# A change to a kernel

A Trainium2 kernel in Tile. Each change is traced through the code before it is run; then its result is given, and at the end why.

## The inputs

From the reference program:

~~~python
D_MODEL = 1024
BATCH = 1
SEQ = 4096
DEPTH = 1
D_MIX = D_MODEL
HEAD_DIM = 64
N_HEADS = 8
N_KV_HEADS = 2
Q_PER_KV = N_HEADS // N_KV_HEADS
D_ATTN = N_HEADS * HEAD_DIM
D_KV = N_KV_HEADS * HEAD_DIM
WINDOW = 128
BLOCK = 128
N_GM_GROUPS = 8
GM_GROUP_DIM = 64
D_GM = N_GM_GROUPS * GM_GROUP_DIM
CHUNK = 128
D_IN = D_ATTN + 2 * D_KV + D_ATTN + 3 * D_GM
EPS = 1e-6
NEG_INF = -1e30
kernel_name = "hymba_style_bidir_attn_gmlp_hybrid"
_first_inputs = setup_inputs
_narrow_inputs = setup_inputs
_drawn_inputs = setup_inputs
def setup_inputs(seed: int = 0) -> dict:
    key = jax.random.key(seed)
    ks = jax.random.split(key, 12)
    f32 = jnp.float32
    x = jax.random.normal(ks[0], (BATCH, SEQ, D_MODEL), f32)
    c = jax.random.normal(ks[1], (BATCH, D_MODEL), f32)
    w_ada = jax.random.normal(ks[2], (DEPTH, D_MODEL, 3 * D_MODEL), f32) * D_MODEL ** -0.5
    b_ada = jax.random.normal(ks[3], (DEPTH, 3 * D_MODEL), f32) * 0.02
    norm_gain = 1.0 + 0.01 * jax.random.normal(ks[4], (DEPTH, D_MODEL), f32)
    w_in = jax.random.normal(ks[5], (DEPTH, D_MODEL, D_IN), f32) * D_MODEL ** -0.5
    q_gain = 1.0 + 0.01 * jax.random.normal(ks[6], (DEPTH, HEAD_DIM), f32)
    k_gain = 1.0 + 0.01 * jax.random.normal(ks[7], (DEPTH, HEAD_DIM), f32)
    sink = jax.random.normal(ks[8], (DEPTH, N_HEADS), f32) * 0.5
    w_s = jax.random.normal(ks[9], (DEPTH, N_GM_GROUPS, CHUNK, CHUNK), f32) * (0.5 * CHUNK ** -0.5)
    b_s = 1.0 + 0.01 * jax.random.normal(ks[10], (DEPTH, N_GM_GROUPS, CHUNK), f32)
    w_out = jax.random.normal(ks[11], (DEPTH, D_MIX, D_MODEL), f32) * D_MIX ** -0.5
    return {"x": x, "c": c, "w_ada": w_ada, "b_ada": b_ada, "norm_gain": norm_gain,
            "w_in": w_in, "q_gain": q_gain, "k_gain": k_gain, "sink": sink,
            "w_s": w_s, "b_s": b_s, "w_out": w_out}
def setup_inputs(seed=0):
    import zlib
    import numpy as np
    out = dict(_first_inputs(seed))
    spreads = {}
    factors = {'norm_gain': 8.0, 'q_gain': 8.0, 'k_gain': 8.0, 'sink': 8.0, 'b_s': 8.0}
    for name, (base, spread) in spreads.items():
        noise = np.random.default_rng([zlib.crc32(name.encode()), seed]).standard_normal(out[name].shape)
        drawn = base * np.exp(spread * noise) if base else spread * noise
        out[name] = __import__('jax').numpy.asarray(drawn.astype(out[name].dtype))
    for name, factor in factors.items():
        out[name] = (out[name] * factor).astype(out[name].dtype)
    return out
def setup_inputs(seed=0):
    out = dict(_narrow_inputs(seed))
    wider = {'norm_gain': 3.51, 'q_gain': 6.61, 'k_gain': 7.17, 'b_s': 6.65}
    for name, times in wider.items():
        mean = out[name].mean()
        out[name] = (mean + times * (out[name] - mean)).astype(out[name].dtype)
    return out
def setup_inputs(seed=0):
    import zlib
    import numpy as np
    out = dict(_drawn_inputs(seed))
    spreads = {}
    factors = {}
    for name, (base, spread) in spreads.items():
        noise = np.random.default_rng([zlib.crc32(name.encode()), seed]).standard_normal(out[name].shape)
        drawn = base * np.exp(spread * noise) if base else spread * noise
        out[name] = __import__('jax').numpy.asarray(drawn.astype(out[name].dtype))
    for name, factor in factors.items():
        out[name] = (out[name] * factor).astype(out[name].dtype)
    return out
~~~

## The kernel

This version passes the check below. Parts that the changes do not touch are left out, as marked.

~~~python
import math
from contextlib import ExitStack
import concourse.bass as bass
import concourse.tile as tile
from concourse import mybir
from concourse.masks import make_identity
F32 = mybir.dt.float32
F32R = mybir.dt.float32r
AF = mybir.ActivationFunctionType
ALU = mybir.AluOpType
AX = mybir.AxisListType
PSUM = bass.MemoryType.PSUM
DRAM = bass.MemoryType.DRAM
P = 128
S = 4096
D = 1024
KC = D // P
NB = S // P
NH = 8
NKV = 2
QPK = NH // NKV
HD = 64
NG = 8
DA = NH * HD
DKV = NKV * HD
DG = NG * HD
C1 = 2 * DA + 2 * DKV
C2 = 3 * DG
EPS = 1e-6
MASKED = -1e34
TUNE = dict(pin0=4, pin1=4, pinx=1, pinb=1, sqb=2, gfb=3, pk=3, pq=0, pg=0, bg0=4, vm=[[], ["v0", "v1", "v2", "v3",
            "v4"], ["v5", "v6", "v7"]], wv0=0.145, wvd=0.15, vx=0.2,
            silu=0.45, ksplit=2, sb=["q1", "g0", "g1", "q0", "q2", "g2"], ch0=28, load=0.02, split=0.0,
            stats=0.525, bg=0.1, qk0=0.08, qkd=0.035, pt0=0.485, ptd=0.0715, pvlag=0.31, trg=0.5,
            fin=0.99, trk=0.93, trq=0.9, order="kqg", unch=0, hp2=30, hpx=0, qeng="V")
def body(tc, x, xT, c, cT, w_adaT, b_adaT, w_gate, b_gate, ngT, w_in, q_gain, k_gain, sink, wsT, bsT, w_out, out):
    nc = tc.nc
    V, A, G, T = nc.vector, nc.scalar, nc.gpsimd, nc.tensor
# ... lines 39 to 45 stand in the diff
    chained = [False]
    def pe(ins):
        if chained[0]:
            tc.keep_in_program_order(ins)
    def mm(ps, lhsT, rhs, start, stop):
        pe(T.matmul(ps, lhsT, rhs, start=start, stop=stop))
    def tr(ps, src):
        pe(T.transpose(ps, src, ident))
    def flat(t):
        return t.rearrange("p a b -> p (a b)")
    ident = const.tile([P, P], F32, name="ident")
    ones = const.tile([P, P], F32, name="ones")
    mhalf = const.tile([P, 16], F32, name="mhalf")
    rstd = const.tile([P, NB], F32, name="rstd")
    gcol = const.tile([P, KC], F32, name="gcol")
# ... lines 61 to 66 left out
    def rsqrt_mean(dst, src, n, width):
        V.tensor_scalar(dst, src, 1.0 / n, EPS, ALU.mult, ALU.add)
        G.tensor_tensor(dst, dst, mhalf[:, :width], ALU.pow)
    def proj_ops(ps, n, xh, xl, wh, wl, c0, first=True, last=True):
        def one(k, j):
            l, r = ((xh, wh), (xh, wl), (xl, wh))[j]
            mm(ps[:, :n], l[k] if isinstance(l, list) else l[:, k], r[k][:, c0 : c0 + n], first and k == 0 and j == 0, last and k == KC - 1 and j == 2)
        return [[(lambda k=k, j=j: one(k, j)) for j in range(3)] for k in range(KC)]
    def split_x(pool, xr, b, eng, bufs=2, pin=False):
        xh = pool.tile([P, KC, P], F32R, tag="xh", name=f"xh{b}", bufs=bufs)
        xl = pool.tile([P, KC, P], F32R, tag="xl", name=f"xl{b}", bufs=bufs)
        A.copy(xh, xr)
        ins = eng.tensor_tensor(xl, xr, xh.bitcast(F32), ALU.subtract)
        if pin:
            tc.keep_in_program_order(ins)
        return xh, xl
    def load_xT(pool, b, bufs=2, tail=False):
# ... lines 84 to 86 left out
    ps_mm, ps_s, ps_t, ps_o = (
        ctx.enter_context(tc.tile_pool(name=f"ps_{t}", bufs=2, space=PSUM)) for t in ("mm", "s", "t", "o")
# ... lines 89 to 96 left out
    base = ctx.enter_context(tc.tile_pool(name="base", bufs=1))
    right = ExitStack()
    wr = right.enter_context(tc.tile_pool(name="w1", bufs=1, side="right"))
    CA = DA + 2 * DKV
    w1h, w1l, wgh, wgl = [], [], [], []
    for k in range(KC):
        w1h.append(wr.tile([P, CA], F32R, name=f"w1h{k}"))
        w1l.append(wr.tile([P, CA], F32R, name=f"w1l{k}"))
    for k in range(KC):
        wgh.append(base.tile([P, DA], F32R, tag=f"h{k}", name=f"wgh{k}"))
        wgl.append(base.tile([P, DA], F32R, tag=f"l{k}", name=f"wgl{k}"))
    bias1 = base.tile([P, C1], F32, tag="bias1", name="bias1")
    ap = base
# ... lines 110 to 112 left out
    kgain = cp.tile([P, HD], F32, name="kgain")
# ... lines 114 to 116 left out
    for j in range(NKV):
        G.memset(kT[j][1][HD:].bitcast(F32), 0.0)
# ... lines 119 to 125 left out
    def load_tok(b, pool=None):
        d = blk[b]
        xt = (pool or ap).tile([P, D], F32, tag="xtok", name=f"xtok{b}", bufs=1)
        ins = nc.sync.dma_start(xt, x[b * P : (b + 1) * P])
        if b >= NS and TUNE["pinx"]:
            tc.keep_in_program_order(ins)
        d["xt"] = xt
    def stats1(b):
        xt = blk[b]["xt"]
        A.activation(xt, xt, AF.Square, accum_out=rstd[:, b : b + 1])
        rsqrt_mean(rstd[:, b : b + 1], rstd[:, b : b + 1], D, 1)
    def split1(b):
        blk[b]["xh"], blk[b]["xl"] = split_x(ap, blk[b]["xr"], b, G, pin=TUNE["pin0"] <= b <= TUNE["pin1"])
    def post(b, n, ps):
        {"k": post_kv, "q": post_q, "g": post_g}[n](b, ps)
    def main1(b, n, ps, done):
# ... lines 142 to 146 left out
        fs = [f for kk in proj_ops(ps, w, blk[b]["xh"], blk[b]["xl"], wh, wl, c0) for f in kk]
# ... lines 148 to 151 left out
    def mains1(i):
        parts = []
        if NS <= i < NB:
            parts = [(i, n) for n in TUNE["order"]]
        if i == NB - 1:
            parts.remove((i, "g"))
        if i == NB:
            parts = [(NB - 1, "g")]
        if i >= NB:
            parts += [(f, "f") for f in TUNE["vm"][i - NB]]
# ... lines 162 to 169 left out
    NC = 4
    NF = 8
    xs, w2, vfs = {}, {}, {}
    raws2, n_split = {}, {"x": 0, "v": 0}
    fill = [f for part in TUNE["vm"] for f in part]
    last_use = {int(f[1]): n for n, f in enumerate(fill)}
    def load_v(b):
        if b < NF:
            raws2[b] = load_xT(base, b, tail=True)
    def split_v(b):
        while n_split["x"] < NF and (n_split["x"] < 2 or last_use[n_split["x"] - 2] < b):
            n = n_split["x"]
            xs[n] = split_x(base, raws2[n], f"{n}v", G)
            n_split["x"] += 1
            load_v(n + 2)
    def split_wf(upto):
        while n_split["v"] < min(upto, KC // 2):
            n_split["v"] += 1
            split_w2(n_split["v"] - 1)
    def evac_v(b, ps):
# ... lines 190 to 202 stand in the diff
        box = {}
        def start():
            split_v(fill.index(f))
            split_wf(KC)
            box["f"] = [q for kk in proj_ops(ps, DG, *xs[b], *w2["v"], 0) for q in kk]
        def end():
            evac_v(b, ps)
            split_v(fill.index(f) + 1)
        ops = [(0, start)] + [(216, lambda n=n: box["f"][n]()) for n in range(3 * KC)]
        return ops + [(0, end)]
    with tc.tile_pool(name="start", bufs=1) as st:
        scb = st.tile([P, D], F32, name="scb")
        qgain = st.tile([P, HD], F32, name="qgain")
        make_identity(nc, ident)
        V.memset(ones, 1.0)
        V.memset(mhalf, -0.5)
        for h in range(NH):
            G.memset(pow2[:, h : h + 1], float(2 ** (h + 1)))
        G.memset(pow2[:, NH:], 1.0)
        nc.sync.dma_start(scb, c.to_broadcast([P, D]))
        A.activation(scb, scb, AF.Silu)
        nc.sync.dma_start(scolg, cT)
        A.activation(scolg, scolg, AF.Silu)
# ... lines 226 to 228 left out
        def ada_col(part, k, dst):
            w = st.tile([P, D], F32, tag="wada", name=f"wada{part}_{k}", bufs=4)
            r0 = part * D + k * P
# ... lines 232 to 242 left out
        def start_x(b):
            blk[b] = {}
            if b < 2:
                blk[b]["xh"], blk[b]["xl"] = split_x(base, xr0 if b == 0 else load_xT(base, b), b, V if b == 0 else G)
            else:
                xh, xl = [], []
                for i in range(2):
                    t = [base.tile([P, KC // 2, P], (F32, F32R, F32R)[j], tag=("ph", "ph", "pl")[j], name=f"x2{i}{j}", bufs=4)
                         for j in range(3)]
                    nc.sync.dma_start(t[0], xT[b][:, i * KC // 2 : (i + 1) * KC // 2])
                    A.copy(t[1], t[0])
                    G.tensor_tensor(t[2], t[0], t[1].bitcast(F32), ALU.subtract)
                    xh += [t[1][:, k] for k in range(KC // 2)]
                    xl += [t[2][:, k] for k in range(KC // 2)]
                blk[b]["xh"], blk[b]["xl"] = xh, xl
            blk[b]["ops"] = [
                proj_ops(pss[b, n], w, blk[b]["xh"], blk[b]["xl"], wh, wl, c0, n != "k" or b != 1, n != "k" or b != 0)
# ... lines 260 to 262 left out
        def masks():
            tmp = st.tile([P, D], F32, tag="xtok", name="tmp", bufs=1)
            jmp, tmpd = tmp[:, :P], tmp[:, P : 4 * P].rearrange("p (r i) -> p r i", r=3)
            G.iota(jmp, pattern=[[1, P]], base=0, channel_multiplier=-1, allow_small_or_imprecise_dtypes=True)
            tc.keep_in_program_order(V.tensor_scalar_add(tmpd[:, 0], jmp, -128.0))
            G.affine_select(out=tmpd[:, 0], in_=tmpd[:, 0], compare_op=ALU.is_ge, fill=MASKED, base=0,
                            pattern=[[1, P]], channel_multiplier=-1)
            tc.keep_in_program_order(V.tensor_scalar_mul(tmpd[:, 1], jmp, -1.0))
            tc.keep_in_program_order(V.tensor_tensor(tmpd[:, 1], tmpd[:, 1], jmp, ALU.min))
            tc.keep_in_program_order(V.tensor_scalar(tmpd[:, 2], jmp, -1.0, -128.0, ALU.mult, ALU.add))
            G.affine_select(out=tmpd[:, 2], in_=tmpd[:, 2], compare_op=ALU.is_ge, fill=MASKED, base=0,
# ... lines 274 to 278 left out
        def bias_step(k):
            ada_col(0, k, shift)
            sk, (raw, rawg) = shift[:, k : k + 1], raws[k]
            V.tensor_add(sk, sk, bada[:, 0, k : k + 1])
            if k == 0:
                V.tensor_scalar_mul(bias1[:, :CA], raw, sk)
                A.activation(bias1[:, CA:], rawg, AF.Copy, scale=sk)
            else:
                V.scalar_tensor_tensor(bias1[:, :CA], raw, sk, bias1[:, :CA], ALU.mult, ALU.add)
                t = base.tile([P, 2, DA], F32, tag="qT", name=f"tb{k}", bufs=2)[:, 0]
                A.activation(t, rawg, AF.Copy, scale=sk)
                G.tensor_tensor(bias1[:, CA:], bias1[:, CA:], t, ALU.add)
        xr0 = None
        def scale_step(k):
# ... lines 293 to 296 left out
            raw = st.tile([P, CA], F32, tag="raw", name=f"w1raw{k}", bufs=4)
            tag, bufs = ("th", 1) if k % 4 == 3 else ("gf", 3)
            rawg = base.tile([P, DA], F32, tag=tag, name=f"wgraw{k}", bufs=bufs)
            raws.append((raw, rawg))
            nc.sync.dma_start(raw, w_in[k * P : (k + 1) * P, :CA])
            if k == 0:
                xr0 = load_xT(base, 0)
            nc.sync.dma_start(rawg, w_in[k * P : (k + 1) * P, CA:C1])
            A.activation(w1h[k], raw, AF.Copy, scale=gk)
            if k == 0:
                start_x(0)
            A.activation(wgh[k], rawg, AF.Copy, scale=gk)
        scale_step(0)
        for k in range(KC):
            (raw, rawg), gk = raws[k], gcol[:, k : k + 1]
            if k + 1 < KC:
                scale_step(k + 1)
            V.scalar_tensor_tensor(w1l[k], raw, gk, w1h[k].bitcast(F32), ALU.mult, ALU.subtract)
            t = base.tile([P, DA], F32, tag="qf", name=f"tg{k}", bufs=2)
            G.tensor_scalar(t, rawg, gk, 1.0, ALU.mult, ALU.mult)
            G.tensor_tensor(wgl[k], t, wgh[k].bitcast(F32), ALU.subtract)
# ... lines 318 to 330 left out
            for b in range(NS - (k == 0 or k == KC - 1)):
                for kk in (0, 1) if b == NS - 1 and k == 1 else (k,):
                    for g in blk[b]["ops"]:
                        for f in g[kk]:
                            f()
        nc.sync.dma_start(qgain, q_gain.to_broadcast([P, HD]))
        nc.sync.dma_start(kgain, k_gain.to_broadcast([P, HD]))
        nc.sync.dma_start(sinkb, sink.to_broadcast([P, NH]))
        for i, g in enumerate(blk[NS - 1]["ops"]):
            for f in g[KC - 1]:
                f()
            if i == 0:
                T.matmul(pk2[:, W2:], ones, bias1[:, DA : DA + W2], start=True, stop=True)
                A.copy(bias1[:, DA : DA + W2], pk2[:, W2:])
        V.scalar_tensor_tensor(kgain, kgain, 1.0 / math.sqrt(HD), qgain, ALU.mult, ALU.mult)
        V.tensor_scalar_mul(nsink, sinkb, -1.0)
    hq = p1.enter_context(tc.tile_pool(name="q1", bufs=1, reuse_waits="tile"))
    hp = p1.enter_context(tc.tile_pool(name="h1", bufs=2, reuse_waits="tile"))
    def alloc_qk(b):
        d = blk[b]
        if "ss" not in d:
            d["ss"] = hp.tile([P, NH + NKV], F32, tag="ss", name=f"ss{b}")
            d["sq"] = hq.tile([P, NH + NKV, HD], F32, tag="sq", name=f"sq{b}", bufs=TUNE["sqb"])
    def post_kv(b, pk):
# ... lines 355 to 357 left out
        kvf = hq.tile([P, 2, NKV, HD], F32, tag="kvf", name=f"kvf{b}", bufs=2)
# ... lines 359 to 361 left out
        A.activation(d["sq"][:, NH:], kvf[:, 0], AF.Square)
        d["done"] = d.get("done", 0) + 1
        v = kvf[:, 1]
        vs = hp.tile([P, NKV, 2, HD], F32R, tag="vs", name=f"vs{b}", bufs=5)
        A.mul(vs[:, :, 0], v, 0.5)
        V.scalar_tensor_tensor(vs[:, :, 1], v, 0.5, vs[:, :, 0].bitcast(F32), ALU.mult, ALU.subtract)
# ... lines 368 to 373 left out
    def post_q(b, pq):
        d = blk[b]
        rs = rstd[:, b : b + 1]
        qf = base.tile([P, NH, HD], F32, tag="qf", name=f"qf{b}", bufs=2)
        V.scalar_tensor_tensor(flat(qf), pq, rs, bias1[:, :DA], ALU.mult, ALU.add)
# ... lines 379 to 384 left out
    def rnorm(b, c0, c1):
        sq, ss = blk[b]["sq"][:, c0:c1], blk[b]["ss"][:, c0:c1]
        V.tensor_reduce(ss, sq, axis=AX.X, op=ALU.add)
# ... lines 388 to 398 left out
    def norm_k(b):
        d = blk[b]
        ss, k = d["ss"], d["k"]
        E = G if b < TUNE["pk"] else V
        E.tensor_mul(k, k, ss[:, NH:].unsqueeze(2).to_broadcast([P, NKV, HD]))
        E.tensor_mul(k, k, kgain.unsqueeze(1).to_broadcast([P, NKV, HD]))
    def norm_q(b):
        d = blk[b]
        ss, qf = d["ss"], d["q"]
# ... lines 408 to 413 left out
    def tr_k(b):
        pt = ps_t.tile([P, P], F32, tag="t", name=f"pkT{b}")
        tr(pt, flat(blk[b]["k"]))
        for j in range(NKV):
            src = pt[j * HD : (j + 1) * HD]
# ... lines 419 to 422 left out
    def tr_q(b):
# ... lines 424 to 429 left out
        for e in range(2):
            src = pt[e * HD : (e + 1) * HD]
# ... lines 432 to 466 left out
        A.activation(t, t, AF.Exp, bias=m[:, i : i + 1], scale=-1.0, accum_out=d["den", j][:, i : i + 1])
# ... lines 468 to 519 left out
    def bg_bias2(n):
        k, t = divmod(n, 3)
# ... lines 522 to 525 left out
        ins = nc.sync.dma_start(w, w_in[k * P : (k + 1) * P, C1 + c0 : C1 + c0 + 512])
        if TUNE["pinb"]:
            tc.keep_in_program_order(ins)
# ... lines 529 to 533 left out
    def end_bias2(t):
# ... lines 535 to 537 left out
        A.copy(acc, pb)
    def sides1(i):
        s = []
        def add(pos, f):
            s.append((pos, len(s), f))
        if 5 <= i + 2 < NB:
            add(TUNE["load"], lambda: load1(i + 2))
        if NS < i + 1 < NB:
# ... lines 546 to 554 left out
        if 0 <= a < NB:
            for b in range(NB):
# ... lines 557 to 562 left out
            for n, (j, q) in enumerate(seq):
# ... lines 564 to 567 left out
        if i == NB - 1:
# ... lines 569 to 572 left out
        if i == NB:
# ... lines 574 to 576 left out
        if i <= NB:
# ... lines 578 to 580 left out
    def run_iter(i):
# ... lines 582 to 585 left out
        for cst, f in ops:
            while side and side[0][0] * total <= t:
                side.pop(0)[2]()
# ... lines 589 to 592 left out
    def end_bias1(c0, w):
        pb = ps_mm.tile([P, 512], F32, tag="mm", name=f"pb1_{c0}")
        mm(pb[:, :w], ones, bias1[:, c0 : c0 + w], True, True)
        A.copy(bias1[:, c0 : c0 + w], pb[:, :w])
# ... lines 597 to 602 left out
    for kk in proj_ops(pss[2, "g"], DA, blk[2]["xh"], blk[2]["xl"], wgh, wgl, 0):
        for f in kk:
# ... lines 605 to 614 left out
    vr = None
    pending = list(range(KC // 2))
    loaded = {}
    def load_w2():
        if not pending:
            return
        k2 = pending.pop(0)
        name = f"w2raw{k2}"
        c0 = C1 + DG
        if k2 == 1:
            raw = []
            for j in range(2):
                raw.append(base.tile([P, DG], F32, tag="bgw", name=f"{name}_{j}", bufs=2))
                nc.sync.dma_start(raw[j], w_in[(2 * k2 + j) * P : (2 * k2 + j + 1) * P, c0 : c0 + DG])
        else:
            if k2 == 0:
                t = base.tile([P, D], F32, tag="xtok", name=name, bufs=1).rearrange("p (k c) -> p k c", k=2)
            else:
                t = vr.tile([P, 2, DG], F32, tag="raw2", name=name, bufs=3)
            raw = [t[:, j] for j in range(2)]
            src = w_in[2 * k2 * P : (2 * k2 + 2) * P, c0 : c0 + DG]
            nc.sync.dma_start(t, src.rearrange("(k p) c -> p k c", p=P))
        loaded[k2] = raw
    def split_w2(k2):
        raw = loaded.pop(k2)
        for j in range(2):
# ... lines 641 to 643 left out
            r = raw[j]
            if j == 0:
                V.tensor_scalar_mul(h, r, gk)
                V.scalar_tensor_tensor(l, r, gk, h.bitcast(F32), ALU.mult, ALU.subtract)
            else:
                G.tensor_scalar(r, r, gk, 1.0, ALU.mult, ALU.mult)
                A.copy(h, r)
                G.tensor_tensor(l, r, h.bitcast(F32), ALU.subtract)
        load_w2()
    for i in range(NS, NB + LAG):
        chained[0] = TUNE["ch0"] < i < NB + TUNE["unch"]
        run_iter(i)
        if i == NB - 1:
            right.close()
            vr = right.enter_context(tc.tile_pool(name="w2v", bufs=1, side="right", reuse_waits="tile"))
            w2["v"] = [[vr.tile([P, DG], F32R, tag=f"{t}{k}", name=f"w2v{t}{k}") for k in range(KC)] for t in "hl"]
# ... lines 660 to 664 left out
    pp = p2.enter_context(tc.tile_pool(name="pp", bufs=1, reuse_waits="tile"))
    H = KC // 2
    NP = NB // 2
    ORDER = (("A11", "B11", "X"), ("S2", "T2", "Y"), ("S3", "T3", "Z"), ("S1", "T1", "Y"), ("A12", "B21", "X"),
             ("S4", "B22", "Y"), ("A22", "T4", "Z"))
    SETS = tuple(m for _, m, _ in ORDER)
    wts, staged, raw3, opnd, sums3, banks, E, chunk = {}, {}, {}, {}, {}, {}, {}, {}
    gate = []
    def operand(pool, n, tag, bufs):
        o = pool.tile([P, 2, H, P], F32R, tag=tag, name=f"o{n}", bufs=bufs)
        opnd[n] = o[:, 0], o[:, 1]
    for n in ("A11", "S2"):
        operand(pp, n, f"o{n}", 1)
    for n in ("S1", "S2"):
        sums3[n] = pp.tile([P, 512], F32, name=f"sum{n}")
    ts = []
    for i, t in enumerate(("qf", "qf", "gf", "th", "qT", "qT", "gf", "ph", "pl", "ph", "pl", "ph", "pl", "ph")):
        n = {"qf": 2, "gf": 3, "th": 1, "qT": 2, "ph": 4, "pl": 4}[t]
        if t == "qT":
            q = base.tile([P, 2, 512], F32R, tag=t, name=f"wst{i}", bufs=n)
            ts += [q[:, 0], q[:, 1]]
        else:
            ts.append(base.tile([P, 512], F32R, tag=t, name=f"wst{i}", bufs=n))
    wts["T3"], wts["T1"] = (ts[:4], ts[4:8]), (ts[8:12], ts[12:])
    for e, t, n in (("uA", "bgw", 2), ("gs0", "bgw", 2), ("yb0", "gf", 3), ("yb1", "pl", 4)):
        E[e] = base.tile([P, 512], F32, tag=t, name=f"e_{e}", bufs=n)
    t4raw = [E["uA"], E["gs0"], E["yb0"], E["yb1"]]
    def split2(b):
# ... lines 693 to 702 stand in the diff
        for kk in proj_ops(ps, DG, *xs[b], *w2["v"], 0):
# ... lines 704 to 717 stand in the diff
            for gi in range(2):
                g = 2 * g2 + gi
                for i, (l, r) in enumerate(((wsh, vh), (wsh, vl), (wsl, vh))):
                    mm(ps[:, gi], l[:, g], flat(r[:, g]), i == 0, i == 2)
            sv = pb.tile([P, NC, 2, HD], F32, tag="sv", name=f"svt{b0}_{g2}", bufs=3)
# ... lines 723 to 743 stand in the diff
            mm(ps, ones, gate[0][:, cs], True, True)
            V.tensor_tensor(gate[0][:, cs], ps, w[:, cs], ALU.add)
    def hl_w(m, k, src, eng):
        h, l = wts[m][0][k], wts[m][1][k]
        A.copy(h, src)
# ... lines 749 to 755 stand in the diff
            for i, m in enumerate(("B11", "T2")):
                wts[m] = [[base.tile([P, 512], F32R, tag=f"{t}{H * i + j}", name=f"w{m}{t}{j}") for j in range(H)] for t in "hl"]
        chunk["ug"] = []
        for kk in (k, k + H):
            t = load_ug(kk)
            A.activation(t, t, AF.Copy, scale=gcol[:, kk : kk + 1])
            chunk["ug"].append(t)
    def sums_w(ra, rb, t):
        V.tensor_tensor(t[:, 0], ra[:, 1], ra[:, 0], ALU.subtract)
        V.tensor_tensor(t[:, 1], rb[:, 1], t[:, 0], ALU.subtract)
        V.tensor_tensor(ra[:, 1], rb[:, 1], ra[:, 1], ALU.subtract)
    def ug_sums(k):
        ra, rb = chunk["ug"]
        t = vr.tile([P, 2, DG], F32, tag="raw2", name=f"ugsum{k}", bufs=3)
        sums_w(ra, rb, t)
        V.tensor_tensor(t4raw[k], rb[:, 0], t[:, 1], ALU.subtract)
        hl_w("B11", k, ra[:, 0], G)
        chunk["t"] = t
    def ug_split(k):
        ra, t = chunk["ug"][0], chunk["t"]
        hl_w("T1", k, t[:, 0], G)
        hl_w("T2", k, t[:, 1], V)
        hl_w("T3", k, ra[:, 1], G)
    def ug_direct(k, t):
        gk = gcol[:, k + H : k + H + 1]
        h, l = (wts["B21"][a][k] for a in range(2))
        A.activation(h, t[:, 0], AF.Copy, scale=gk)
# ... lines 783 to 806 stand in the diff
        staged[m, i] = t
    def split_wm(m, i):
        t = staged.pop((m, i))
        for j in range(2):
            hl_w(m, 2 * i + j, t[:, j], (V, G)[j])
    def load3(p):
        for i in range(2):
            if p < NP:
                nc.sync.dma_start(raw3[p % 2][i], xT[2 * p + i])
            else:
                for h in range(2):
                    nc.sync.dma_start(raw3[p % 2][i][:, H * h : H * h + H], yT[2 * (p - NP) + i][h])
        if p < NP:
            nc.sync.dma_start(gate[0][:, D:], rT[:, 2 * p * P : 2 * (p + 1) * P].to_broadcast([P, 2 * P]))
    def norm3(p):
        if p < NP:
            for i, eng in enumerate((V, G)):
                r = raw3[p % 2][i]
                eng.tensor_tensor(r, r, gate[0][:, D + i * P : D + (i + 1) * P].unsqueeze(1).to_broadcast([P, KC, P]), ALU.mult)
    def quarters(p):
        r = raw3[p % 2]
        return {f"A{i + 1}{h + 1}": flat(r[i][:, H * h : H * h + H]) for i in range(2) for h in range(2)}
    def sum3(p, names):
        q = quarters(p) | sums3
        for n in names:
            a, b, op = {"S1": ("A21", "A22", ALU.add), "S2": ("S1", "A11", ALU.subtract),
                        "S3": ("A11", "A21", ALU.subtract), "S4": ("A12", "S2", ALU.subtract)}[n]
            G.tensor_tensor(sums3[n], q[a], q[b], op)
    def prep3(p, i):
        n = ORDER[i][0]
        src = (quarters(p) | sums3)[n]
        h, l = opnd[n]
        A.copy(flat(h), src)
        V.tensor_tensor(flat(l), src, flat(h).bitcast(F32), ALU.subtract)
    def prod3(p, i):
        n, m, z = ORDER[i]
        if i < 3:
            pool, t = {"X": (ps_mm, "mm"), "Y": (ps_o, "o"), "Z": (ps_s, "s")}[z]
            banks[z] = pool.tile([P, 512], F32, tag=t, name=f"o{z}{p}")
        ps, (xh, xl), (wh, wl) = banks[z], opnd[n], wts[m]
        for k in range(H):
# ... lines 848 to 856 stand in the diff
        def times_sv(gs, sv):
            A.activation(gs, gs, AF.Silu)
            G.tensor_tensor(gs, gs, sv, ALU.mult)
        if i == 0:
            V.tensor_tensor(p1, X, bias2[:, 2 * DG :], ALU.add)
# ... lines 862 to 869 stand in the diff
            times_sv(gs1, E["sv1"])
        if i == 4:
            V.tensor_tensor(uA, X, bias2[:, :DG], ALU.add)
        if i == 5:
            V.tensor_tensor(gs0, Y, p1, ALU.add)
            times_sv(gs0, E["sv0"])
            V.tensor_tensor(uA, uA, gs0, ALU.mult)
        if i == 6:
            V.tensor_tensor(uB, Z, uB, ALU.add)
            V.tensor_tensor(uB, uB, gs1, ALU.mult)
    def tr_y(p):
        for c, n in enumerate(("uA", "uB")):
            pt = ps_t.tile([P, 4, P], F32, tag="t", name=f"yT{p}_{c}")
            for i in range(4):
                tr(pt[:, i], E[n][:, i * P : (i + 1) * P])
            y = E[f"yb{c}"]
            A.copy(y, flat(pt))
            nc.scalar.dma_start(yT[2 * p + c][1], y.rearrange("p (a b) -> p a b", a=4))
    XQ = (("gs0", "sv0", "gs1", "sv1"), ("uA", "uB", "yb0", "yb1"))
    def load_x3(p):
        for n in range(4):
            i, h = divmod(n, 2)
            r0 = (2 * (p - NP) + i) * P
            nc.sync.dma_start(E[XQ[p % 2][n]], x[r0 : r0 + P, h * 512 : (h + 1) * 512])
    def post_out(p, i):
        p1, u2, u4 = E["p1"], gate[0][:, :512], gate[0][:, 512:D]
        x11, x12, x21, x22 = (E[n] for n in XQ[p % 2])
        z = None
        if i == 0:
            A.copy(p1, banks["X"])
            G.tensor_tensor(x12, x12, p1, ALU.add)
        if i == 1:
            V.tensor_tensor(u2, banks["Y"], p1, ALU.add)
            G.tensor_tensor(x21, x21, u2, ALU.add)
        if i == 3:
            V.tensor_tensor(u4, banks["Y"], p1, ALU.add)
            G.tensor_tensor(x22, x22, u4, ALU.add)
            z, dst, b, h = "Z", x22, 1, 1
        if i == 4:
            z, dst, b, h = "X", x11, 0, 0
        if i == 5:
            z, dst, b, h = "Y", x12, 0, 1
        if i == 6:
            z, dst, b, h = "Z", x21, 1, 0
        if z:
            V.tensor_tensor(dst, banks[z], dst, ALU.add)
            r0 = (2 * (p - NP) + b) * P
            nc.sync.dma_start(out[r0 : r0 + P, h * 512 : (h + 1) * 512], dst)
    pbs = ExitStack()
    pb = pbs.enter_context(tc.tile_pool(name="pb", bufs=1, reuse_waits="tile"))
    wsh = pb.tile([P, NG, P], F32R, name="wsh")
    wsl = pb.tile([P, NG, P], F32R, name="wsl")
    bs = pb.tile([P, NG], F32, name="bs")
# ... lines 923 to 942 stand in the diff
            pt = ps_t.tile([P, P], F32, tag="t", name="prT")
# ... lines 944 to 961 stand in the diff
        if b == 15:
            end_gate()
# ... lines 964 to 977 stand in the diff
    for n, t, bufs in (("S3", "xh", 2), ("S1", "xl", 2), ("A12", "xh", 2), ("S4", "xl", 2), ("A22", "xtok", 1)):
        operand(base, n, t, bufs)
# ... lines 980 to 1008 stand in the diff
                for n in ("S3", "S4"):
                    sums3[n] = pc.tile([P, 512], F32, name=f"sum{n}")
# ... lines 1011 to 1044 stand in the diff
def kernel(x, c, w_ada, b_ada, norm_gain, w_in, q_gain, k_gain, sink, w_s, b_s, w_out):
    import numpy as np
    import concourse.bacc as bacc
    from concourse.bass_utils import run_bass_kernel_spmd
    def cols(a, n):
        return np.ascontiguousarray(np.asarray(a).reshape(n, KC, P).transpose(2, 0, 1))
    x = np.asarray(x).reshape(S, D)
    w_ada = np.asarray(w_ada).reshape(D, 3 * D)
    b_ada = np.asarray(b_ada).reshape(3, D)
    arrays = {
        "x": np.ascontiguousarray(x),
        "xT": np.ascontiguousarray(x.reshape(NB, P, KC, P).transpose(0, 3, 2, 1)),
        "c": np.ascontiguousarray(np.asarray(c).reshape(1, D)),
        "cT": cols(c, 1).reshape(P, KC),
        "w_adaT": np.ascontiguousarray(w_ada[:, : 2 * D].T),
        "b_adaT": cols(b_ada[:2], 2),
        "w_gate": np.ascontiguousarray(w_ada[:, 2 * D :]),
        "b_gate": np.ascontiguousarray(b_ada[2:3]),
        "ngT": cols(norm_gain, 1).reshape(P, KC),
        "w_in": np.ascontiguousarray(np.asarray(w_in).reshape(D, C1 + C2)),
        "q_gain": np.ascontiguousarray(np.asarray(q_gain).reshape(1, HD)),
        "k_gain": np.ascontiguousarray(np.asarray(k_gain).reshape(1, HD)),
        "sink": np.ascontiguousarray(np.asarray(sink).reshape(1, NH)),
        "wsT": np.ascontiguousarray(np.asarray(w_s).reshape(NG, P, P).transpose(2, 0, 1)),
        "bsT": np.ascontiguousarray(np.asarray(b_s).reshape(NG, P).T),
        "w_out": np.ascontiguousarray(np.asarray(w_out).reshape(D, D)),
    }
    nc = bacc.Bacc("TRN2", target_bir_lowering=False, num_devices=1)
    args = [
        nc.dram_tensor(n, a.shape, mybir.dt.from_np(a.dtype), kind="ExternalInput").ap() for n, a in arrays.items()
    ]
    args.append(nc.dram_tensor("out", (S, D), F32, kind="ExternalOutput").ap())
# ... lines 1077 to 1079 left out
    return r.results[0]["out"].reshape(1, S, D)
~~~

## The check

Each version is built for the chip and then run in the instruction-level simulator with its race detector on. The run must end, and the outputs must be finite and agree with the reference within bounds. A version can fail by a data race, a semaphore race, a deadlock, NaN or inf, wrong values, a read of memory that it has not written, or a refusal by the build. The simulator fills memory that was never written with NaN and refuses most reads of bytes that still belong to an earlier tile. Tile gives a tile its slot at its first write; tiles of one tag take their slots in the order in which the code first writes them, while other ready work may be reordered; a deadlock over slots is found when the kernel is built.

## Change 1, to the kernel above

~~~diff
--- before.py
+++ after.py
@@ -39,7 +39,7 @@
     ctx = ExitStack()
     const = ctx.enter_context(tc.tile_pool(name="const", bufs=1))
     dram = ctx.enter_context(tc.tile_pool(name="dram", bufs=1, space=DRAM))
-    svB = [dram.tile([P, DG], F32, name=f"sv{b}") for b in range(NB)]
+    svB = [dram.tile([4, P, DG], F32, name=f"sv{b}") for b in range(NB // 4)]
     rT = dram.tile([1, S], F32, name="rT")
     yT = [[dram.tile([P, 4, P], F32, name=f"yT{b}_{h}") for h in range(2)] for b in range(NB)]
     wB = {m: dram.tile([P, KC // 2, 512], F32, name=f"wB_{m}") for m in ("B11", "T2", "T3", "T1", "B21", "B22", "T4")}
@@ -190,13 +190,6 @@
         pool, tag, bufs = (base, f"h{b}", 1) if NC <= b < NF else (vr, "vf", NC)
         vfs[b] = pool.tile([P, NG, HD], F32, tag=tag, name=f"vf{b}", bufs=bufs)
         V.scalar_tensor_tensor(flat(vfs[b]), ps, rstd[:, b : b + 1], bias2[:, DG : 2 * DG], ALU.mult, ALU.add)
-    def norm_v(b, sq):
-        vf = vfs[b]
-        A.activation(sq, vf, AF.Square)
-        ss = base.tile([P, NG], F32, tag="ssv", name=f"ssv{b}", bufs=4)
-        V.tensor_reduce(ss, sq, axis=AX.X, op=ALU.add)
-        rsqrt_mean(ss, ss, HD, NG)
-        V.tensor_mul(vf, vf, ss.unsqueeze(2).to_broadcast([P, NG, HD]))
     def main_f(f):
         b = int(f[1])
         ps = ps_mm.tile([P, 512], F32, tag="mm", name=f"pv2_{b}")
@@ -693,10 +686,8 @@
         raw = load_xT(base, b)
         xh = base.tile([P, KC, P], F32R, tag="xh", name=f"xh{b}", bufs=2)
         xl = base.tile([P, KC, P], F32R, tag="xl", name=f"xl{b}", bufs=2)
-        for i, eng in enumerate((G, V)):
-            k = slice(i * H, (i + 1) * H)
-            A.copy(xh[:, k], raw[:, k])
-            eng.tensor_tensor(xl[:, k], raw[:, k], xh[:, k].bitcast(F32), ALU.subtract)
+        A.copy(xh, raw)
+        G.tensor_tensor(xl, raw, xh.bitcast(F32), ALU.subtract)
         xs[b] = xh, xl
     def proj2(b):
         ps = bank("mo", f"pv2_{b}")
@@ -704,14 +695,25 @@
             for f in kk:
                 f()
         evac_v(b, ps)
-    def norm2(b):
-        sq = base.tile([P, D], F32, tag="xtok", name=f"sqv{b}", bufs=1)
-        norm_v(b, sq[:, :DG].rearrange("p (g d) -> p g d", g=NG))
+    def norm_a(b):
+        sq = base.tile([P, 2, NG, HD], F32, tag="xtok", name=f"sqv{b}", bufs=1)
+        ss = base.tile([P, 2 * NG], F32, tag="ssv", name=f"ssv{b}", bufs=2)
+        for i in range(2):
+            A.activation(sq[:, i], vfs[b + i], AF.Square)
+            V.tensor_reduce(ss[:, i * NG : (i + 1) * NG], sq[:, i], axis=AX.X, op=ALU.add)
+        rsqrt_mean(ss, ss, HD, 2 * NG)
+        sss[b] = ss
+    def norm_b(b):
+        ss = sss.pop(b)
+        for i in range(2):
+            vf = vfs[b + i]
+            V.tensor_mul(vf, vf, ss[:, i * NG : (i + 1) * NG].unsqueeze(2).to_broadcast([P, NG, HD]))
     def hl_v(b):
-        c = b % NC
-        vf = vfs.pop(b)
-        A.copy(vh[:, :, c], vf)
-        V.tensor_tensor(vl[:, :, c], vf, vh[:, :, c].bitcast(F32), ALU.subtract)
+        for n in (b, b + 1):
+            c = n % NC
+            vf = vfs.pop(n)
+            A.copy(vh[:, :, c], vf)
+            V.tensor_tensor(vl[:, :, c], vf, vh[:, :, c].bitcast(F32), ALU.subtract)
     def mix(b0):
         for g2 in range(NG // 2):
             ps = ps_s.tile([P, 2, NC * HD], F32, tag="s", name=f"sv{b0}_{g2}")
@@ -723,21 +725,21 @@
             for gi in range(2):
                 g = 2 * g2 + gi
                 A.activation(sv[:, :, gi], ps[:, gi].rearrange("p (c e) -> p c e", c=NC), AF.Identity, bias=bs[:, g : g + 1])
-            for c in range(NC):
-                nc.scalar.dma_start(svB[b0 + c][:, g2 * P : (g2 + 1) * P], sv[:, c].rearrange("p a e -> p (a e)"))
+            nc.scalar.dma_start(svB[b0 // NC][:, :, g2 * P : (g2 + 1) * P].rearrange("c t e -> t c e"),
+                                sv.rearrange("p c a e -> p c (a e)"))
     def bg_gate(k):
         if k == 0:
             gate.append(base.tile([P, C1], F32, tag="bias1", name="gate"))
         g = gate[0][:, :D]
         w = vr.tile([P, D], F32, tag="raw2", name=f"wg{k}", bufs=3)
-        nc.sync.dma_start(w, w_gate[k * P : (k + 1) * P])
+        tc.keep_in_program_order(nc.sync.dma_start(w, w_gate[k * P : (k + 1) * P]))
         if k == 0:
             V.tensor_scalar_mul(g, w, scolg[:, 0:1])
         else:
             V.scalar_tensor_tensor(g, w, scolg[:, k : k + 1], g, ALU.mult, ALU.add)
     def end_gate():
         w = vr.tile([P, D], F32, tag="raw2", name="bgate", bufs=3)
-        nc.sync.dma_start(w, b_gate.to_broadcast([P, D]))
+        tc.keep_in_program_order(nc.sync.dma_start(w, b_gate.to_broadcast([P, D])))
         for i in range(2):
             cs = slice(i * 512, (i + 1) * 512)
             ps = ps_t.tile([P, 512], F32, tag="t", name=f"gps{i}")
@@ -749,7 +751,8 @@
         eng.tensor_tensor(l, src, h.bitcast(F32), ALU.subtract)
     def load_ug(k):
         t = vr.tile([P, 2, DG], F32, tag="raw2", name=f"ugraw{k}", bufs=3)
-        nc.sync.dma_start(t, w_in[k * P : (k + 1) * P, C1:].rearrange("p (t c) -> p t c", t=3)[:, 0::2])
+        tc.keep_in_program_order(
+            nc.sync.dma_start(t, w_in[k * P : (k + 1) * P, C1:].rearrange("p (t c) -> p t c", t=3)[:, 0::2]))
         return t
     def ug_rows(k):
         if k == 0:
@@ -783,24 +786,31 @@
         V.scalar_tensor_tensor(l, t[:, 0], gk, h.bitcast(F32), ALU.mult, ALU.subtract)
         G.tensor_scalar(t[:, 1], t[:, 1], gk, 1.0, ALU.mult, ALU.mult)
         hl_w("B22", k, t[:, 1], G)
-    def wo_rows(k):
-        chunk["r"] = []
-        for kk in (k, k + H):
-            t = vr.tile([P, 2, 512], F32, tag="raw2", name=f"woraw{kk}", bufs=3)
-            tc.keep_in_program_order(nc.sync.dma_start(flat(t), w_out[kk * P : (kk + 1) * P]))
-            V.tensor_mul(flat(t), flat(t), gate[0][:, :D])
-            chunk["r"].append(t)
-    def wo_sums(k):
+    def wo_step(k, n):
+        if n == 0:
+            chunk["r"] = []
+            for kk in (k, k + H):
+                t = vr.tile([P, 2, 512], F32, tag="raw2", name=f"woraw{kk}", bufs=3)
+                tc.keep_in_program_order(nc.sync.dma_start(flat(t), w_out[kk * P : (kk + 1) * P]))
+                chunk["r"].append(t)
+            return
         ra, rb = chunk["r"]
-        t = vr.tile([P, 2, 512], F32, tag="raw2", name=f"wosum{k}", bufs=3)
-        sums_w(ra, rb, t)
-        for m, src in (("B11", ra[:, 0]), ("T1", t[:, 0]), ("T2", t[:, 1]), ("T3", ra[:, 1]), ("B21", rb[:, 0]), ("B22", rb[:, 1])):
-            nc.sync.dma_start(wB[m][:, k], src)
-        chunk["t4"] = (rb[:, 0], t[:, 1])
-    def wo_last(k):
-        b21, t2 = chunk["t4"]
-        V.tensor_tensor(b21, b21, t2, ALU.subtract)
-        nc.sync.dma_start(wB["T4"][:, k], b21)
+        if n < 3:
+            r = chunk["r"][n - 1]
+            tc.keep_in_program_order(V.tensor_mul(flat(r), flat(r), gate[0][:, :D]))
+        if n == 3:
+            t = chunk["t"] = vr.tile([P, 2, 512], F32, tag="raw2", name=f"wosum{k}", bufs=3)
+            V.tensor_tensor(t[:, 0], ra[:, 1], ra[:, 0], ALU.subtract)
+            V.tensor_tensor(t[:, 1], rb[:, 1], t[:, 0], ALU.subtract)
+        if n == 4:
+            t = chunk["t"]
+            V.tensor_tensor(ra[:, 1], rb[:, 1], ra[:, 1], ALU.subtract)
+            for m, src in (("B11", ra[:, 0]), ("T1", t[:, 0]), ("T2", t[:, 1]), ("T3", ra[:, 1]), ("B21", rb[:, 0]), ("B22", rb[:, 1])):
+                nc.sync.dma_start(wB[m][:, k], src)
+        if n == 5:
+            V.tensor_tensor(rb[:, 0], rb[:, 0], chunk["t"][:, 1], ALU.subtract)
+            nc.sync.dma_start(wB["T4"][:, k], rb[:, 0])
+    WO = {4: 0, 9: 1, 11: 2, 13: 3, 16: 4, 18: 5}
     def stage_w(m, i):
         t = vr.tile([P, 2, 512], F32, tag="raw2", name=f"st{m}_{i}", bufs=3)
         nc.sync.dma_start(t, wB[m][:, 2 * i : 2 * i + 2])
@@ -848,9 +858,9 @@
             for j, (l, r) in enumerate(((xh, wh), (xh, wl), (xl, wh))):
                 pe(T.matmul(ps, l[:, k], r[k], start=i < 3 and k == 0 and j == 0, stop=k == H - 1 and j == 2,
                             skip_group_check=i >= 3))
-    def sv3(p):
-        for i in range(2):
-            nc.sync.dma_start(E[f"sv{i}"], svB[2 * p + i])
+    def sv3(p, blocks=(0, 1)):
+        for i in blocks:
+            nc.sync.dma_start(E[f"sv{i}"], svB[2 * p // NC][(2 * p + i) % NC])
     def post_ug(p, i):
         p1, uA, uB, gs0, gs1 = (E[n] for n in ("p1", "uA", "uB", "gs0", "gs1"))
         X, Y, Z = (banks.get(n) for n in "XYZ")
@@ -862,8 +872,6 @@
         if i == 1:
             V.tensor_tensor(uB, Y, p1, ALU.add)
             G.tensor_tensor(uB, uB, bias2[:, DG : 2 * DG], ALU.add)
-        if i == 2:
-            sv3(p)
         if i == 3:
             V.tensor_tensor(gs1, Y, p1, ALU.add)
             V.tensor_tensor(gs1, Z, gs1, ALU.add)
@@ -923,20 +931,25 @@
     vh = pb.tile([P, NG, NC, HD], F32R, name="vh")
     vl = pb.tile([P, NG, NC, HD], F32R, name="vl")
     rrow = pb.tile([NB, P], F32, name="rrow")
+    sss = {}
     split2(NF)
-    for b in range(NC):
-        norm2(b)
-        hl_v(b)
+    for b in range(0, NF, 2):
+        norm_a(b)
+        norm_b(b)
+        if b < NC:
+            hl_v(b)
     wsr = vr.tile([P, D], F32, tag="raw2", name="wsr", bufs=3)
     wsr3 = wsr.rearrange("p (g t) -> p g t", g=NG)
     nc.sync.dma_start(wsr3, wsT)
     nc.sync.dma_start(bs, bsT)
     A.copy(wsh, wsr3)
     G.tensor_tensor(wsl, wsr3, wsh.bitcast(F32), ALU.subtract)
-    hl_next = NC
+    direct = {}
     for b in range(NF, NB):
         if b + 1 < NB:
             split2(b + 1)
+        if b == NB - 1:
+            load3(0)
         proj2(b)
         if b == NF:
             mix(0)
@@ -944,18 +957,17 @@
             tr(pt[:NB], rstd)
             A.copy(rrow, pt[:NB])
             nc.scalar.dma_start(rT.rearrange("o (b t) -> (o b) t", t=P), rrow)
-            for n in range(NC, NF):
-                norm2(n)
+            for n in range(NC, NF, 2):
                 hl_v(n)
-        if b == NF + 2:
+        if b == NF + 1:
             mix(NC)
-            for n in (NF, NF + 1):
-                hl_v(n)
-        if b >= NF + NC and b % NC == 0:
-            mix(b - NC)
-        norm2(b)
-        if b >= NF + 2:
-            hl_v(b)
+        if b > NF + NC and b % NC == 1:
+            mix(b - NC - 1)
+        if b % 2:
+            norm_a(b - 1)
+        elif b > NF:
+            norm_b(b - 2)
+            hl_v(b - 2)
         if 11 <= b < 15:
             bg_gate(2 * (b - 11))
             bg_gate(2 * (b - 11) + 1)
@@ -964,14 +976,17 @@
         if 16 <= b < 28:
             (ug_rows, ug_sums, ug_split)[(b - 16) % 3]((b - 16) // 3)
         if b == NB - 3:
-            direct = {k: load_ug(k + H) for k in range(3)}
+            direct.update((k, load_ug(k + H)) for k in range(2))
         if b == NB - 2:
             raw3[0] = [base.tile([P, KC, P], F32, tag="xraw", name=f"r3_0{i}", bufs=2) for i in range(2)]
-            load3(0)
-            norm3(0)
-            sum3(0, ("S1", "S2"))
-            prep3(0, 0)
+            t = vr.tile([P, 2, 512], F32, tag="raw2", name="sum34", bufs=3)
+            sums3["S3"], sums3["S4"] = t[:, 0], t[:, 1]
+    norm3(0)
+    sum3(0, ("S1", "S2", "S3", "S4"))
+    prep3(0, 0)
     prep3(0, 1)
+    norm_b(NB - 2)
+    hl_v(NB - 2)
     V.tensor_tensor(bias2[:, DG : 2 * DG], bias2[:, :DG], bias2[:, 2 * DG :], ALU.subtract)
     for n in ("p1", "uB", "gs1", "sv1"):
         E[n] = vr.tile([P, 512], F32, tag="vf", name=f"e_{n}", bufs=NC)
@@ -980,29 +995,28 @@
     for i, m in enumerate(("B21", "B22")):
         wts[m] = [[vr.tile([P, 512], F32R, tag=f"{t}{H * i + j}", name=f"w{m}{t}{j}") for j in range(H)] for t in "hl"]
     todo = [(m, i) for m in SETS for i in range(2)]
-    for p in range(2 * NP):
-        if p and p + 1 < 2 * NP:
-            if p > NP:
-                load_x3(p + 1)
-            norm3(p + 1)
-            sum3(p + 1, ("S1", "S2", "S3", "S4"))
-        if p == NP - 3:
+    LAST = 2 * 7 * NP
+    for t in range(LAST):
+        p, i = divmod(t, 7)
+        if t == 7 * (NP - 3):
             for _ in range(3):
                 stage_w(*todo.pop(0))
-        for i in range(7):
-            prod3(p, i)
-            if i == 1 and 0 < p <= NP:
-                tr_y(p - 1)
-            (post_ug if p < NP else post_out)(p, i)
-            if i == 3 and p and p + 2 < 2 * NP:
-                load3(p + 2)
-            if 1 <= p < 13 and i == 4:
-                (wo_rows, wo_sums, wo_last)[(p - 1) % 3]((p - 1) // 3)
-            if p == 0 and i == 1:
-                for k in range(H):
-                    if k == 1:
-                        direct[3] = load_ug(3 + H)
+        prod3(p, i)
+        if i == 1 and 0 < p <= NP:
+            tr_y(p - 1)
+        (post_ug if p < NP else post_out)(p, i)
+        if p == 0:
+            if i < 2:
+                for k in range(2 * i, 2 * i + 2):
                     ug_direct(k, direct[k])
+                if i == 0:
+                    direct.update((k, load_ug(k + H)) for k in range(2, 4))
+                prep3(0, i + 2)
+            if i == 2:
+                sv3(0, (1,))
+                for q in (4, 5, 6):
+                    prep3(0, q)
+            if i == 3:
                 mix(NB - NC)
                 pbs.close()
                 pc = p2.enter_context(tc.tile_pool(name="pc", bufs=1, reuse_waits="tile"))
@@ -1011,34 +1025,48 @@
                 E["sv0"] = pc.tile([P, 512], F32, name="e_sv0")
                 wts["T4"] = [[pc.tile([P, 512], F32R, name=f"wT4{t}{k}") for k in range(H)] for t in "hl"]
                 raw3[1] = [pc.tile([P, KC, P], F32, name=f"r3_1{i}") for i in range(2)]
-                sum3(0, ("S3", "S4"))
-                for q in range(2, 7):
-                    prep3(0, q)
+                load3(1)
+                sv3(0, (0,))
                 for k in range(H):
-                    hl_w("T4", k, t4raw[k], G)
-                load3(1)
-            if p == 0:
-                if i == 2:
-                    norm3(1)
-                    sum3(1, ("S1", "S2", "S3", "S4"))
-                    for q in range(3):
-                        prep3(1, q)
-                if i > 2:
-                    prep3(1, i)
-                if i == 4:
-                    load3(2)
-            elif p + 1 < 2 * NP:
-                prep3(p + 1, i)
-            n = 7 * (p - NP + 1) + i - 2
-            if 0 <= n < 7:
-                for q in range(2):
-                    split_wm(SETS[n], q)
-                    if todo:
-                        stage_w(*todo.pop(0))
-            if p == NP - 1 and i == 6:
-                load_x3(NP)
-            if p == NP and i == 2:
-                load_x3(NP + 1)
+                    hl_w("T4", k, t4raw[k], (V, G)[k % 2])
+            if i == 4:
+                norm3(1)
+                load3(2)
+                sum3(1, ("S1", "S2", "S3", "S4"))
+            if i == 5:
+                prep3(1, 0)
+                prep3(1, 1)
+            if i == 6:
+                for q in (2, 3, 4):
+                    prep3(1, q)
+        else:
+            if t + 5 < LAST:
+                prep3(*divmod(t + 5, 7))
+            if p + 1 < 2 * NP:
+                if i == 0:
+                    norm3(p + 1)
+                    sum3(p + 1, ("S1", "S2"))
+                if i == 1:
+                    sum3(p + 1, ("S3", "S4"))
+                    if p > NP:
+                        load_x3(p + 1)
+            if i == 1 and p < NP:
+                sv3(p)
+            if i == 3 and p + 2 < 2 * NP:
+                load3(p + 2)
+        k, n = divmod(t - 7, 21)
+        if 0 <= k < H and n in WO:
+            wo_step(k, WO[n])
+        n = t - 7 * (NP - 1) - 2
+        if 0 <= n < 7:
+            for q in range(2):
+                split_wm(SETS[n], q)
+                if todo:
+                    stage_w(*todo.pop(0))
+        if t == 7 * NP - 1:
+            load_x3(NP)
+        if t == 7 * NP + 2:
+            load_x3(NP + 1)
     p2.close()
     right.close()
     ctx.close()
~~~

### Trace

1. The diff, hunk by hunk.
   - `svB` becomes 8 DRAM tiles `[4, P, DG]` instead of 32 of `[P, DG]`.
   - `norm_v` is removed.
   - `split2` becomes one A copy and one G subtract over the whole `[P, KC, P]`.
   - `norm2` becomes `norm_a`/`norm_b` on block pairs; `ssv` is `[P,16]` with 2 bufs, `sq` in `xtok` is `[P,2,NG,HD]`; `hl_v` takes two blocks.
   - `mix` stores all four blocks with one DMA per `g2`.
   - The `bg_gate`, `end_gate` and `load_ug` DMAs are pinned.
   - `wo_rows/sums/last` become `wo_step` with the table `WO`.
   - `sv3` takes a block list; its call leaves `post_ug`.
   - The block loop 8..31 is rescheduled; `load3(0)` moves to b=31; S3/S4 of pass 0 live in `sum34` (tag `raw2`).
   - The last loop runs over `t`, with `prep3` five steps ahead and `mix(28)` at p=0, i=3.

2. `svB` shapes. Source `sv.rearrange("p c a e -> p c (a e)")` is [128,4,128]; a and e are adjacent, so they merge. Destination `svB[b0 // NC][:, :, g2*P:(g2+1)*P]` rearranged "t c e" is [128,4,128]. The SBUF partition stays in dim 0, as the Trainium skill's DMA page requires, and no destination element repeats. Four `g2` trips cover 512 columns. The reader uses `svB[2*p // NC][(2*p+i) % NC]`: p=0 gives svB[0][0..1], p=7 gives svB[3][2..3], p=15 gives svB[7][2..3]. These match `b0 + c`.

3. Norm pairs. `mhalf` is `[P,16]`, and `rsqrt_mean(ss, ss, HD, 2 * NG)` needs exactly 16 columns. `sq` holds 2*8*64*4 = 4096 bytes, the same as `[P, D]`. `ssv` holds 16*4*2 bytes against 8*4*4, so it does not grow. Each half of `ss` is filled by its own reduce before the pow. `sss = {}` is set before the first call.

4. Is every block normalised before `hl_v`, and hl'd before its mix?
   - Before the loop, pairs 0,2,4,6 get both norms, and `hl_v` runs for 0 and 2.
   - b=8: `mix(0)`, then `hl_v(4)`, `hl_v(6)`.
   - b=9: `mix(4)`, then `norm_a(8)`, whose vf9 came from `proj2(9)` in the same trip.
   - b=10: `norm_b(8)`, `hl_v(8)`, overwriting vh chunks 0,1 after mix(4).
   - b=12: `hl_v(10)`; b=13: `mix(8)`; b=14: `hl_v(12)`.
   - b=28: `hl_v(26)`; b=29: `mix(24)`; b=30: `hl_v(28)`; b=31: `norm_a(30)`.
   - After the loop: `norm_b(30)`, `hl_v(30)`; `mix(28)` follows at t=3.
   Every block appears once, and each overwrite follows its mix.

5. Slots of `vf` (4). On an even trip b-2, b-1 and b are alive before `hl_v(b-2)`: three. On an odd trip there are two. Blocks 4..7 sit in base tags `h4..h7` and are consumed at b=8, before the `T2` tiles created at b=16 take those tags. The `E` tiles p1, uB, sv1, gs1 are first written from t=0 on, after `hl_v(30)`, which itself waits on nothing later.

6. Slots of `raw2` (3), the tightest tag. The ug work ends at b=27 with `ug_split(3)`. At b=29 direct 0 and 1 take two slots. `sum34` is first written by `sum3(0, ...)` after the loop: third slot. At t=0 `ug_direct(0)` and `(1)` stand before the loads of direct 2 and 3, so two slots come free. Does `ug_direct` wait on something later? It writes `B21`/`B22` in vr tags h0..7, l0..7, whose last readers are the matmuls of `proj2(31)`; no. `sum34` is last read by `prep3(0, 5)` at t=2. At t=11 `woraw` takes two slots after direct 2 and 3 finished at t=1; `wosum` at t=20 takes the third. The next loads come at t=32, after the step at t=25 released all three. The last wo step is t=7+63+18=88, and the three `stage_w` come at t=91. No cycle; the newly pinned DMAs follow this same feasible order.

7. `raw3` and the gate row. `load3(0)` at b=31 writes tiles created at b=30, after `split2(31)` had been issued at the head of b=30. `gate[0][:, D:]` is one buffer: `norm3(0)` precedes `load3(1)` (t=3); `norm3(1)` precedes `load3(2)` (t=4); later, `norm3(p+1)` at i=0 precedes `load3(p+2)` at i=3. `raw3[p%2]` is overwritten at i=3, while `prep3(p,6)` stands at i=1 by t+5. For p=0, all `prep3(0,q)` are issued by t=2 and `load3(2)` comes at t=4.

8. `sums3` single buffers. In pass p, i=0: `prep3(p,5)` reads S4, then `sum3(p+1, S1,S2)` overwrites S1 and S2, last read at index 3 and 1 of p. At i=1: `prep3(p,6)`, then S3 and S4 are overwritten. S4 uses the new S2, written at i=0. For p=0, S3/S4 are rebound to pc tiles at t=3, after their reads at t=0 and t=2, and first written at t=4.

9. `opnd` single buffers. `prep3(p+1, j)` is issued at i=j+2, after `prod3(p, j)`. The start: indices 0,1 before the loop, 2 at t=0, 3 at t=1, 4..6 at t=2, each before its product. Pass 1: 0,1 at t=5, 2..4 at t=6, then t=7 gives `divmod(12,7)` = (1,5). No gap or repeat. The end: t=218 gives (31,6) and the guard stops there.

10. `mix(28)` at i=3 with bank Z open. `prod3(0,2)` holds one of the two `ps_s` slots until i=6. Can mix's four `s` tiles pass through the other? Each is one 2 KiB bank, evacuated by two A activations into `sv`, which need nothing from Z. They run one after another and `oZ1` comes only at pass 1. Its `start` flags clear only its own bank, as the Trainium skill's PSUM page says, so Z's partial sums survive.

11. `sv` tiles. `sv3(0,(1,))` at t=2 fills sv1 before `post_ug(0,3)`. `E["sv0"]` is created at t=3, filled by `sv3(0,(0,))`, read at i=5. For p≥1 both load at i=1, after last reads at i=3 and i=5 of p-1. Pass 14 reads svB[7], written at t=3.

12. The T4 split at t=3 reads uA, gs0, yb0, yb1; uA is overwritten at i=4, gs0 at i=5. T4 is needed at i=6. Order holds.

13. Weights and output half. `n = t - 107` equals the old formula; B11 is rewritten at p=15, i=2, after its product at i=0. `load_x3(16)` at t=111 follows `post_ug(15,6)`; `load_x3(17)` at t=114 follows `tr_y(15)` at i=1; later ones at i=1 overwrite the set of p-1. `wo_step` keeps the arithmetic of `sums_w`: t0 and t1 use the old ra1, which is replaced only at n=4; T4's update of rb0 follows the B21 store in code.

14. Names. The loop variable `t` is not reassigned in its body; inner `for t in "hl"` are comprehensions. `k` and `n` are recomputed after the inner loops clobber them.

15. Weighing. No fault was found. The riskiest new access is `sum34` as third holder of `raw2` beside direct 0 and 1; it is closed by `ug_direct(k, direct[k])` standing before `direct.update(...)` at i=0 and by `prep3(0, q)` at i=2. The residual risk is a scheduler cycle from the added pins. The forecast is a pass.

Verdict before the run: it passes the check (chance of passing: 86 in 100).

### Result

The version passed the check. It also gave the right result on a Trainium2 chip.

## Why change 1 passed

A near version read memory that it had not written, or went out of bounds:

~~~text
RuntimeError: Attempt to read data for sbuf tensor e_sv1_11331 (id: 1724) accessed memory that's potentially conflicting with
  - vf31_11301 (line 191, 
~~~

From that version to this one:

~~~diff
--- before.py
+++ after.py
@@ -859,6 +859,6 @@
                 pe(T.matmul(ps, l[:, k], r[k], start=i < 3 and k == 0 and j == 0, stop=k == H - 1 and j == 2,
                             skip_group_check=i >= 3))
-    def sv3(p):
-        for i in range(2):
+    def sv3(p, blocks=(0, 1)):
+        for i in blocks:
             nc.sync.dma_start(E[f"sv{i}"], svB[2 * p // NC][(2 * p + i) % NC])
     def post_ug(p, i):
@@ -1014,4 +1014,5 @@
                 prep3(0, i + 2)
             if i == 2:
+                sv3(0, (1,))
                 for q in (4, 5, 6):
                     prep3(0, q)
@@ -1026,5 +1027,5 @@
                 raw3[1] = [pc.tile([P, KC, P], F32, name=f"r3_1{i}") for i in range(2)]
                 load3(1)
-                sv3(0)
+                sv3(0, (0,))
                 for k in range(H):
                     hl_w("T4", k, t4raw[k], (V, G)[k % 2])
~~~

The place that the near version broke is the first read of `E["sv1"]`. In pass 0 `post_ug(0, 3)` runs `times_sv(gs1, E["sv1"])`, and it is called before the `if i == 3:` block of the same trip. `e_sv1` is a tile of tag `vf`, whose four slots held the v blocks just before.

The near version's only pass-0 load is `sv3(0)` inside that `i == 3` block, after the read. Nothing had been written under `e_sv1`, so the bytes were still those of block 31. The message says this: a read of `e_sv1` "potentially conflicting with" `vf31`.

The passing version issues `sv3(0, (1,))` at `i == 2`, one trip earlier, so the DMA is the tile's first write and the read depends on it. Only block 1 can go there: `E["sv0"]` is created in pool `pc` at `i == 3`. `sv3(0, (0,))` fills it there, before its read at `i == 5`. The kernel before the change had `sv3(p)` in `post_ug` at `i == 2`, the protection that the near version lost.

Later passes load both at `i == 1`, after the previous pass's reads at 3 and 5. The deciding rule, that the simulator refuses most reads of a tile not yet written under its own name, comes from the stated check and the message.

The trace in hindsight. Step 11 decided it: "`sv3(0,(1,))` at t=2 fills sv1 before `post_ug(0,3)`", which is exactly the line that the near version lacks. In step 9 the wording `i=j+2` holds within pass p only for j up to 4, and indices 5 and 6 fall at i=0 and i=1 of the next pass, as steps 8 and 7 have it. The recount agrees: t=11, 20, 25, 88 and 91 for `raw2`, (31,6) at t=218, and `n = t - 107`.

Step 15 named `sum34` as the riskiest access; the near run failed at `e_sv1` instead. Step 7 rests on the left-out body of `load_xT` for the sharing of tag `xraw`. The pass settles the doubt over a slot cycle from the added pins, and the build's acceptance of the rearranged store in `mix`; the right result on the chip is stated separately.

To carry over. When a reschedule moves a tile's load out of the function that also holds its reader, check in the first pass that the load is still issued before that reader, for each tile the load fills.
